# A change to a kernel

A Trainium2 kernel in Tile. Each change is traced through the code before it is run; then its result is given, and at the end why.

## The inputs

From the reference program:

~~~python
D_MODEL = 1024
BATCH = 1
SEQ = 512
DEPTH = 2
MLSTM_HEADS = 4
MLSTM_QK_DIM = 64
MLSTM_V_DIM = 128
MLSTM_CHUNK = 128
ATTN_HEADS = 8
ATTN_HEAD_DIM = 64
DILATED_BRANCHES = ((128, 1), (512, 4), (2048, 16))
ATTN_BLOCK = 128
REL_BUCKETS = 32
REL_MAX_DIST = 2048
CONV_CH = 512
CONV_K = 3
SGU_CH = 512
SGU_GROUPS = 4
SGU_GROUP_CH = SGU_CH // SGU_GROUPS
SGU_CHUNK = 128
D_FF = 2816
FFN_RES_W = 0.5
LN_EPS = 1e-5
DEEPNORM_ALPHA = (2 * DEPTH) ** 0.25
DEEPNORM_BETA = (8 * DEPTH) ** -0.25
N_EVEN = (DEPTH + 1) // 2
N_ODD = DEPTH // 2
MLSTM_QK_W = MLSTM_HEADS * MLSTM_QK_DIM
MLSTM_V_W = MLSTM_HEADS * MLSTM_V_DIM
ATTN_W = ATTN_HEADS * ATTN_HEAD_DIM
AB_SPLITS = (MLSTM_QK_W, MLSTM_QK_W, MLSTM_V_W, MLSTM_V_W, MLSTM_HEADS, MLSTM_HEADS, ATTN_W, ATTN_W, ATTN_W)
AB_IN_W = sum(AB_SPLITS)
AB_MIX_W = MLSTM_V_W + ATTN_W
CD_SPLITS = (CONV_CH, CONV_CH, CONV_CH, SGU_CH, SGU_CH)
CD_IN_W = sum(CD_SPLITS)
CD_MIX_W = CONV_CH + SGU_CH
_drawn_inputs = setup_inputs
def setup_inputs(seed: int = 0) -> dict:
    key = jax.random.key(seed)
    ks = jax.random.split(key, 24)
    f32 = jnp.float32
    D = D_MODEL
    def nrm(k, shape, s):
        return jax.random.normal(k, shape, f32) * s
    return {
        'x': nrm(ks[0], (BATCH, SEQ, D), 1.0),
        'c': nrm(ks[1], (BATCH, D), 1.0),
        'rel_bias': nrm(ks[2], (REL_BUCKETS, ATTN_HEADS), 0.5),
        'ada_w': nrm(ks[3], (DEPTH, D, 9 * D), 0.2 * D ** -0.5),
        'ada_b': nrm(ks[4], (DEPTH, 9 * D), 0.02),
        'ln_g': 1.0 + nrm(ks[5], (DEPTH, 3, D), 0.02),
        'ln_b': nrm(ks[6], (DEPTH, 3, D), 0.02),
        'ffn_w_gate': nrm(ks[7], (DEPTH, 2, D, D_FF), D ** -0.5),
        'ffn_w_up': nrm(ks[8], (DEPTH, 2, D, D_FF), D ** -0.5),
        'ffn_w_down': nrm(ks[9], (DEPTH, 2, D_FF, D), DEEPNORM_BETA * D_FF ** -0.5),
        'ab_w_in': nrm(ks[10], (N_EVEN, D, AB_IN_W), D ** -0.5),
        'ab_w_out': nrm(ks[11], (N_EVEN, AB_MIX_W, D), DEEPNORM_BETA * AB_MIX_W ** -0.5),
        'ab_b_igate': nrm(ks[12], (N_EVEN, MLSTM_HEADS), 0.1),
        'ab_b_fgate': jnp.linspace(3.0, 6.0, MLSTM_HEADS, dtype=f32)[None] + nrm(ks[13], (N_EVEN, MLSTM_HEADS), 0.1),
        'cd_w_in': nrm(ks[14], (N_ODD, D, CD_IN_W), D ** -0.5),
        'cd_w_out': nrm(ks[15], (N_ODD, CD_MIX_W, D), DEEPNORM_BETA * CD_MIX_W ** -0.5),
        'cd_conv_w': nrm(ks[16], (N_ODD, CONV_K, CONV_CH), CONV_K ** -0.5),
        'cd_conv_b': nrm(ks[17], (N_ODD, CONV_CH), 0.02),
        'cd_sgu_ln_g': 1.0 + nrm(ks[18], (N_ODD, SGU_GROUPS, SGU_GROUP_CH), 0.02),
        'cd_sgu_ln_b': nrm(ks[19], (N_ODD, SGU_GROUPS, SGU_GROUP_CH), 0.02),
        'cd_sgu_w': nrm(ks[20], (N_ODD, SGU_GROUPS, SGU_CHUNK, SGU_CHUNK), SGU_CHUNK ** -0.5),
        'cd_sgu_b': 1.0 + nrm(ks[21], (N_ODD, SGU_GROUPS, SGU_CHUNK), 0.1),
    }
def setup_inputs(seed=0):
    import zlib
    import numpy as np
    out = dict(_drawn_inputs(seed))
    spreads = {}
    factors = {'rel_bias': 2.685,
     'ab_b_igate': 3.179,
     'cd_conv_b': 8.0,
     'cd_sgu_ln_g': 8.0,
     'cd_sgu_ln_b': 8.0,
     'cd_sgu_b': 3.636}
    for name, (base, spread) in spreads.items():
        noise = np.random.default_rng([zlib.crc32(name.encode()), seed]).standard_normal(out[name].shape)
        drawn = base * np.exp(spread * noise) if base else spread * noise
        out[name] = jnp.asarray(drawn.astype(out[name].dtype))
    for name, factor in factors.items():
        out[name] = (out[name] * factor).astype(out[name].dtype)
    return out
~~~

## The kernel

This version passes the check below. Parts that the changes do not touch are left out, as marked.

~~~python
import math
from contextlib import ExitStack
import numpy as np
import concourse.bass as bass
import concourse.bacc as bacc
import concourse.tile as tile
from concourse import mybir
from concourse._compat import with_exitstack
from concourse.bass_utils import run_bass_kernel_spmd
F32 = mybir.dt.float32
F32R = mybir.dt.float32r
I32 = mybir.dt.int32
AF = mybir.ActivationFunctionType
ALU = mybir.AluOpType
AX = mybir.AxisListType
P = 128
D = 1024
S = 512
KT = D // P
DFF = 2816
NJ = DFF // P
CHUNKS = (6, 8, 8)
DEPTH = 2
ALPHA = (2 * DEPTH) ** 0.25
EPS = 1e-5
HALF = 256
RW = (0.5, 1.0, 0.5, 0.5, 1.0, 0.5)
NEG = -1.0e30
C_C = 0
C_ADAB = C_C
C_LNG = C_ADAB + 144
C_LNB = C_LNG + 48
C_CW = C_LNB + 48
C_CB = C_CW + 12
C_GB = C_CB + 4
C_N = C_GB + 1
K_ID = 0
K_ONE = 128
K_TRI = 256
K_N = 384
M_MSK = 0
M_SEL = 128
M_SEL2 = 640
M_N = 896
@with_exitstack
def tile_kernel(ctx, tc, prm, crow, cst, mst, oneh, relb, xin, adaw, wgu, wd6, wd8, abfm, abtm, abg, about, cdfm, cdtm, cdout,
                lnv, sguw, sgub, out):
    nc = tc.nc
    PS = bass.MemoryType.PSUM
    cp = ctx.enter_context(tc.tile_pool(name="cp", bufs=1))
    wp = ctx.enter_context(tc.tile_pool(name="wp", bufs=3))
    rp = ctx.enter_context(tc.tile_pool(name="rp", bufs=2))
    ap_ = ctx.enter_context(tc.tile_pool(name="ada", bufs=3))
    wk = ctx.enter_context(tc.tile_pool(name="wk", bufs=7))
    sm = ctx.enter_context(tc.tile_pool(name="sm", bufs=4))
    pm = ctx.enter_context(tc.tile_pool(name="pm", bufs=3, space=PS))
    pa = ctx.enter_context(tc.tile_pool(name="pa", bufs=3, space=PS))
    pb = ctx.enter_context(tc.tile_pool(name="pb", bufs=2, space=PS))
    dp = ctx.enter_context(tc.tile_pool(name="dp", bufs=1, space=bass.MemoryType.DRAM))
    V, A, T = nc.vector, nc.scalar, nc.tensor
    uid = [0]
    def nm(s):
        uid[0] += 1
        return f"{s}{uid[0]}"
    def W2(shape=(P, S), dt=F32):
        return wk.tile(list(shape), dt, tag="w2", name=nm("w2_"))
    def W1(shape=(P, HALF), dt=F32):
        return wk.tile(list(shape), dt, tag="w1", name=nm("w1_"), bufs=10)
    def SM(shape, dt=F32, tag="sm", bufs=4, pool=None):
        return (pool or sm).tile(list(shape), dt, tag=tag, name=nm("sm_"), bufs=bufs)
    def PM(shape=(P, S)):
        return pm.tile(list(shape), F32, tag="mm", name=nm("pm_"))
    def PA(shape=(P, S)):
        return pa.tile(list(shape), F32, tag="a", name=nm("pa_"))
    def PB(shape=(P, S)):
        return pb.tile(list(shape), F32, tag="b", name=nm("pb_"))
    prm_t = cp.tile([P, C_N], F32, name="prm_t", tag="prm_t")
    sc_t = cp.tile([P, D], F32, name="sc_t", tag="sc_t")
    cst_t = cp.tile([P, K_N], F32, name="cst_t", tag="cst_t")
    X = cp.tile([P, KT, S], F32, name="X", tag="X")
    XH = cp.tile([P, KT, S], F32R, name="XH", tag="XH")
    XL = cp.tile([P, KT, S], F32R, name="XL", tag="XL")
    ID = cst_t[:, K_ID:K_ID + P]
    ONE = cst_t[:, K_ONE:K_ONE + P]
    TRI = cst_t[:, K_TRI:K_TRI + P]
    mod = [cp.tile([P, 24], F32, name=f"mod{i}", tag=f"mod{i}") for i in range(6)]
    inv = cp.tile([P, P], F32, name="inv", tag="inv")
    def raw_unit(src, shape):
        raw = rp.tile([P] + shape, F32, tag="raw", name=nm("raw"))
        nc.sync.dma_start(raw, src)
        return raw
    def split(h, l, v):
        A.copy(h, v)
        V.tensor_tensor(out=l, in0=v, in1=h.bitcast(F32), op=ALU.subtract)
    def unit(src, shape, pool=None, tag="w"):
        raw = raw_unit(src, shape)
        pl = pool or wp
        h = pl.tile([P] + shape, F32R, tag=tag + "h", name=nm("wh"))
        l = pl.tile([P] + shape, F32R, tag=tag + "l", name=nm("wl"))
        n = shape[0]
        step = 1 if n <= 2 else n // 2
        for a in range(0, n, step):
            s = slice(a, a + step)
            split(h[:, s], l[:, s], raw[:, s])
        return h, l
    lastmm = []
    SCHED = mybir.DependencyInfo(mybir.DependencyClass.NoSync, mybir.DependencyReason.SCHED_ONLY)
    def mm3(ps, st, mv, first, last):
        T.matmul(ps, st[0], mv[0], start=first, stop=False)
        T.matmul(ps, st[0], mv[1], start=False, stop=False)
        x = T.matmul(ps, st[1], mv[0], start=False, stop=last)
        lastmm[:] = [x.ins.name if hasattr(x, "ins") else x.name]
    def ada_tile(i, t):
        l, s3 = divmod(i, 3)
        w = ap_.tile([P, D], F32, tag="aw", name=nm("aw"))
        ld = nc.sync.dma_start(w, adaw[l, s3 * 24 + t])
        if lastmm:
            tc.add_manual_dep(ld.ins if hasattr(ld, "ins") else ld, lastmm[0], SCHED, reason="not before its turn")
        c0 = C_ADAB + i * 24 + t
        V.tensor_tensor_reduce(out=w, in0=w, in1=sc_t, scale=1.0, scalar=prm_t[:, c0:c0 + 1], op0=ALU.mult, op1=ALU.add,
                               accum_out=mod[i][:, t:t + 1])
    scal = {}
    def ada_scalars(i):
        g = prm_t[:, C_LNG + (i - 1) * 8:C_LNG + i * 8]
        b = prm_t[:, C_LNB + (i - 1) * 8:C_LNB + i * 8]
        At = SM([P, 8], tag="At", bufs=2)
        Bt = SM([P, 8], tag="Bt", bufs=2)
        V.scalar_tensor_tensor(out=At, in0=mod[i][:, 8:16], scalar=1.0, in1=g, op0=ALU.add, op1=ALU.mult)
        V.scalar_tensor_tensor(out=Bt, in0=mod[i][:, 8:16], scalar=1.0, in1=b, op0=ALU.add, op1=ALU.mult)
        V.tensor_tensor(out=Bt, in0=Bt, in1=mod[i][:, 0:8], op=ALU.add)
        scal["A", i], scal["B", i] = At, Bt
        ag = SM([P, 8], tag="ag", bufs=2)
        ab = SM([P, 8], tag="ab", bufs=2)
        V.tensor_scalar(out=ag, in0=g, scalar1=ALPHA, scalar2=None, op0=ALU.mult)
        V.tensor_scalar(out=ab, in0=b, scalar1=ALPHA, scalar2=None, op0=ALU.mult)
        scal["ag", i], scal["ab", i] = ag, ab
    def ada_gate(i):
        Gt = SM([P, 8], tag="Gt", bufs=2)
        V.tensor_scalar(out=Gt, in0=mod[i][:, 16:24], scalar1=1.0, scalar2=RW[i], op0=ALU.add, op1=ALU.mult)
        scal["G", i] = Gt
    bg = []
    pend = []
    defer = []
    def step(q, n=1):
        for _ in range(n):
            if q:
                q.pop(0)()
    def flush(q):
        while q:
            q.pop(0)()
    FULL = slice(0, S)
    HA = slice(0, HALF)
    HB = slice(HALF, S)
    def rsqrt(v, n):
        h = SM([P, n], tag="nh")
        V.tensor_scalar(out=h, in0=v, scalar1=-0.5, scalar2=None, op0=ALU.mult)
        ib = SM([P, n], I32, tag="ni")
        V.tensor_scalar(out=ib, in0=v.bitcast(I32), scalar1=1, scalar2=None, op0=ALU.logical_shift_right)
        y0 = SM([P, n], I32, tag="ny")
        V.tensor_scalar(out=y0, in0=ib, scalar1=-1.0, scalar2=float(0x5F3759DF), op0=ALU.mult, op1=ALU.add)
# ... lines 161 to 169 left out
    def ln_stats(cs, zs):
        pmean = PA([P, HALF])
        T.matmul(pmean, inv, zs, start=True, stop=True)
# ... lines 173 to 182 left out
        V.tensor_tensor(out=sq[:, 0, :], in0=sq[:, 0, :], in1=sq[:, 1, :], op=ALU.add)
# ... lines 184 to 187 left out
        V.tensor_scalar(out=var, in0=pv, scalar1=EPS, scalar2=None, op0=ALU.add)
        r = rsqrt(var, 2)
        pr = PA([P, HALF])
        for t in range(2):
            R = SM([P, P], tag="R", bufs=2)
# ... lines 193 to 196 left out
        return rb
    def layer_norm(i, hh, zs):
        cs = slice(hh * HALF, (hh + 1) * HALF)
        st = {}
        def stats():
            st["rb"] = ln_stats(cs, zs)
        def modulate(k):
            t = W1()
            a, b = (scal[x, i + 1][:, k:k + 1] for x in "AB")
            V.scalar_tensor_tensor(out=t, in0=X[:, k, cs], scalar=a, in1=st["rb"], op0=ALU.mult, op1=ALU.mult)
            A.activation(XH[:, k, cs], t, AF.Identity, bias=b)
            V.scalar_tensor_tensor(out=XL[:, k, cs], in0=t, scalar=b, in1=XH[:, k, cs].bitcast(F32), op0=ALU.add, op1=ALU.subtract)
        def scale(k):
            V.scalar_tensor_tensor(out=X[:, k, cs], in0=X[:, k, cs], scalar=scal["ag", i + 1][:, k:k + 1], in1=st["rb"],
                                   op0=ALU.mult, op1=ALU.mult)
        def shift(k):
            A.activation(X[:, k, :], X[:, k, :], AF.Identity, bias=scal["ab", i + 1][:, k:k + 1])
        def final(k):
            g = prm_t[:, C_LNG + 40 + k:C_LNG + 41 + k]
            b = prm_t[:, C_LNB + 40 + k:C_LNB + 41 + k]
            V.scalar_tensor_tensor(out=X[:, k, cs], in0=X[:, k, cs], scalar=g, in1=st["rb"], op0=ALU.mult, op1=ALU.mult)
            A.activation(X[:, k, cs], X[:, k, cs], AF.Identity, bias=b)
            nc.sync.dma_start(out[:, k, cs], X[:, k, cs])
        if i == 5:
            return [stats] + [lambda k=k: final(k) for k in range(KT)]
        for k in range(KT):
            defer.append(lambda k=k: scale(k))
        if hh == 1:
            for k in range(KT):
                defer.append(lambda k=k: shift(k))
        return [stats] + [lambda k=k: modulate(k) for k in range(KT)]
    def resid(i, d, ps, cs):
        V.scalar_tensor_tensor(out=X[:, d, cs], in0=ps, scalar=scal["G", i][:, d:d + 1], in1=X[:, d, cs],
                               op0=ALU.mult, op1=ALU.add)
    def zsum(zs, d, cs):
        if d == 1:
            V.tensor_tensor(out=zs, in0=X[:, 0, cs], in1=X[:, 1, cs], op=ALU.add)
        elif d > 1:
            V.tensor_tensor(out=zs, in0=zs, in1=X[:, d, cs], op=ALU.add)
    def fm_group(w, sel, cs):
        ps = PM([P, cs.stop - cs.start])
        for k in range(KT):
            mm3(ps, (w[0][:, sel, k, :], w[1][:, sel, k, :]), (XH[:, k, cs], XL[:, k, cs]), k == 0, k == KT - 1)
        return ps
    def tm_group(ws, t):
        ps = PM()
        for k in range(KT):
            u, k4 = divmod(k, 4)
            ts_ = slice(t * P, (t + 1) * P)
            mm3(ps, (XH[:, k, ts_], XL[:, k, ts_]), (ws[u][0][:, k4, :], ws[u][1][:, k4, :]), k == 0, k == KT - 1)
        return ps
    def first_units(i):
        if i in (1, 4):
            tm, fm = (abtm[0], abfm) if i == 1 else (cdtm, cdfm)
            return [lambda u=u: unit(tm[u], [4, S]) for u in range(2)] + [lambda: unit(fm[0], [2, KT, P])]
        if i in FFN_OF:
            return [lambda j=j: unit(wgu[FFN_OF[i], j], [2, KT, P]) for j in range(3)]
        return []
    first = []
    def last_projection(i, group, freed):
        flush(bg)
        if i < 5:
            ada_scalars(i + 1)
            ada_gate(i + 1)
        nxt = first_units(i + 1)
        del first[:]
        zs = [W1(), W1()]
        for d in range(KT):
            group(d, HA)
            zsum(zs[0], d, HA)
        if None in freed and nxt:
            first.append(nxt.pop(0)())
        q = layer_norm(i, 0, zs[0])
        step(q)
        for d in range(KT):
            group(d, HB)
            zsum(zs[1], d, HB)
            step(q)
            if d in freed and nxt:
                first.append(nxt.pop(0)())
        pend.extend(layer_norm(i, 1, zs[1]))
    def ffn(i, f, hp):
        j0 = 0
        for c, n in enumerate(CHUNKS):
            hH = hp.tile([P, 8, S], F32R, tag="hH", name=nm("hH"), bufs=1)
            hL = hp.tile([P, 8, S], F32R, tag="hL", name=nm("hL"), bufs=1)
            def glu(pg, pu, jj, cs):
                ng = cs.stop - cs.start
                sg = (W1 if ng == HALF else W2)([P, ng])
                A.activation(sg, pg, AF.Silu)
                V.tensor_tensor(out=sg, in0=sg, in1=pu, op=ALU.mult)
                split(hH[:, jj, cs], hL[:, jj, cs], sg)
            def gu(w, jj, cs):
                pg = fm_group(w, 0, cs)
                pu = fm_group(w, 1, cs)
                glu(pg, pu, jj, cs)
# ... lines 293 to 315 left out
            def dn(w, d, cs):
                ps = PM([P, cs.stop - cs.start])
                for k in range(n):
                    mm3(ps, (w[0][:, d % 2, k, :], w[1][:, d % 2, k, :]), (hH[:, k, cs], hL[:, k, cs]), k == 0, k == n - 1)
                resid(i, d, ps, cs)
# ... lines 321 to 330 left out
    def mixer0(i, mp):
        def T8(shape, dt=F32):
            return mp.tile(list(shape), dt, tag="t8", name=nm("t8_"), bufs=7)
        def SX(shape, dt=F32, tag="sm", bufs=1):
            return SM(shape, dt, tag, bufs, mp)
        mst_t = mp.tile([P, M_N], F32, name="mst_t", tag="mst_t", bufs=1)
        nc.sync.dma_start(mst_t, mst)
        MSK = mst_t[:, M_MSK:M_MSK + P]
        def sel(h):
            return mst_t[0:4, M_SEL + h * P:M_SEL + (h + 1) * P]
        rb = SX([33, 8], tag="rb")
        nc.sync.dma_start(rb, relb)
        drow = dp.tile([8, P, 640], F32, name="drow", tag="drow")
# ... lines 344 to 351 left out
        mv = T8([P, 4, 4, 130])
        V.memset(mv[:, :, :, 128:130], 1.0)
        mqk = T8([P, 2, 2, S])
        mq, mk = mqk[:, 0], mqk[:, 1]
        def v_evac(t, ps):
            V.tensor_copy(mv[:, t, :, 0:P], ps.rearrange("p (h d) -> p h d", h=4))
        wv, wq = first[0:2], first[2]
# ... lines 359 to 362 left out
        for s_ in range(2):
# ... lines 364 to 375 left out
        for s_ in range(2):
            A.copy(mq[:, s_, HB], fm_group(wq, s_, HB))
        wkk = unit(abfm[1], [2, KT, P])
        for s_ in range(2):
            A.mul(mk[:, s_, :], fm_group(wkk, s_, FULL), 0.125)
        pgt = PB([P, 4, 36])
        for c in range(4):
# ... lines 383 to 390 left out
        V.tensor_scalar(out=t1, in0=gf, scalar1=-1.0, scalar2=None, op0=ALU.mult)
        V.tensor_tensor(out=t2, in0=t1, in1=gf, op=ALU.min)
        A.activation(t2, t2, AF.Exp)
        A.activation(t2, t2, AF.Ln, bias=1.0)
        V.tensor_scalar(out=t1, in0=gf, scalar1=0.0, scalar2=None, op0=ALU.min)
        V.tensor_tensor(out=lf, in0=t1, in1=t2, op=ALU.subtract)
        pc = PB([P, 16])
        T.matmul(pc, TRI, lf.rearrange("p c h -> p (c h)"), start=True, stop=True)
        cum = SX([P, 4, 4], tag="cum")
        V.tensor_copy(cum, pc.rearrange("p (c h) -> p c h", c=4))
        ac = SX([P, 4, 4], tag="ac")
        V.tensor_tensor(out=ac, in0=gi, in1=cum, op=ALU.subtract)
# ... lines 403 to 407 left out
        par = PA([4, S])
# ... lines 409 to 412 left out
        Mr = W2([4, S])
        m = SX([4, 5], tag="m")
        V.memset(m[:, 0:1], 0.0)
        dc = SX([4, 4], tag="dc")
# ... lines 417 to 422 left out
        V.tensor_tensor(out=dc, in0=m[:, 0:4], in1=me, op=ALU.subtract)
        md = SX([4, 2, 4, 4], tag="md")
        for n, r in ((0, m[:, 0:4]), (1, me)):
            V.tensor_tensor(out=md[:, n], in0=r.unsqueeze(2).to_broadcast([4, 4, 4]),
                            in1=ID[0:4, 0:4].unsqueeze(1).to_broadcast([4, 4, 4]), op=ALU.mult)
        pt = PB([P, 3, 4, 4])
        for c in range(4):
            T.transpose(pt[:, 0, c, :], Mr[:, c * P:(c + 1) * P], ID[0:4, 0:4])
        T.matmul(pt[:, 1:3], ONE[0:4, :], md, start=True, stop=True)
        wint = SX([P, 4, 4], tag="wint")
        V.tensor_copy(wint, pt[:, 0])
        mt = SX([P, 4, 4], tag="mt")
        V.tensor_tensor(out=mt, in0=cum, in1=wint, op=ALU.add)
        V.tensor_tensor(out=wint, in0=pt[:, 1], in1=wint, op=ALU.subtract)
        wst = SX([P, 4, 4], tag="wst")
        V.tensor_tensor(out=wst, in0=ac, in1=pt[:, 2], op=ALU.subtract)
# ... lines 439 to 441 left out
        A.activation(emt, mt, AF.Exp, scale=-1.0)
        pd = PB([P, 2, 4])
        for g in range(2):
            T.matmul(pd[:, g, :], mst_t[0:4, M_SEL2 + g * P:M_SEL2 + (g + 1) * P], dc, start=True, stop=True)
        dec = SX([P, 2, 4], tag="dec")
        A.activation(dec, pd, AF.Exp)
        haT = T8([P, 4, S])
        Cs = SX([P, 2, 130], tag="Cs")
        for c in range(4):
# ... lines 451 to 454 left out
            E = W2([P, 2, 2, P])
# ... lines 456 to 459 left out
            num = []
            for e in range(2):
# ... lines 462 to 466 left out
                pn = PB([P, 2, 130])
                for g in range(2):
                    T.matmul(pn[:, g, :], E[:, e, g, :], mv[:, c, 2 * g + e, :], start=True, stop=True)
                num.append(W1([P, 2, 130]))
                if c:
# ... lines 472 to 474 left out
                    ti = W1([P, 2, 130])
                    for g in range(2):
                        h = 2 * g + e
                        A.mul(ti[:, g, :], pi[:, g, :], wint[:, c, h:h + 1])
                    V.tensor_tensor(out=num[e], in0=pn, in1=ti, op=ALU.add)
                else:
                    V.tensor_copy(num[e], pn)
            if c < 3:
                pk = PB([P, 2, P])
                for g in range(2):
                    T.transpose(pk[:, g, :], mk[:, g, s], ID)
                kw = W1([P, 4, 64])
                for h in range(4):
                    V.tensor_scalar(out=kw[:, h, :], in0=pk[:, h // 2, (h % 2) * 64:(h % 2) * 64 + 64],
                                    scalar1=wst[:, c, h:h + 1], scalar2=None, op0=ALU.mult)
                for g in range(2):
                    pC = PB([P, 2, 130])
                    for e in range(2):
                        T.matmul(pC[:, e, :], kw[:, 2 * g:2 * g + 2, :].rearrange("p a b -> p (a b)"),
                                 mv[:, c, 2 * g + e, :], start=True, stop=True)
                    for e in range(2):
                        r = slice(e * 64, e * 64 + 64)
                        if c == 0:
                            V.tensor_copy(Cs[r, g, :], pC[r, e, :])
                        else:
                            V.scalar_tensor_tensor(out=Cs[r, g, :], in0=Cs[r, g, :], scalar=dec[r, g, c:c + 1],
                                                   in1=pC[r, e, :], op0=ALU.mult, op1=ALU.add)
# ... lines 502 to 509 left out
            ht = W2([P, 4, P])
            for h in range(4):
                V.tensor_scalar(out=ht[:, h, :], in0=num[h % 2][:, h // 2, 0:P], scalar1=rd[:, h:h + 1], scalar2=None, op0=ALU.mult)
            pt2 = PA([P, 4, P])
            for h in range(4):
                T.transpose(pt2[:, h, :], ht[:, h, :], ID)
            A.copy(haT[:, :, s], pt2)
        aq = T8([P, 4, S])
        ak = T8([P, 4, S])
        av = T8([P, 4, S])
        for pr_ in range(2):
            w = unit(abfm[2 + pr_], [2, KT, P])
            for s_ in range(2):
                A.mul(aq[:, 2 * pr_ + s_, :], fm_group(w, s_, FULL), -0.125)
            step(bg, 2)
            w = unit(abfm[4 + pr_], [2, KT, P])
            for s_ in range(2):
                A.copy(ak[:, 2 * pr_ + s_, :], fm_group(w, s_, FULL))
            step(bg, 2)
        wv = [unit(abtm[1, u], [4, S]) for u in range(2)]
        for t in range(4):
            A.copy(av[:, t, :], tm_group(wv, t))
            step(bg, 1)
        def attention(qb, yb):
            n = (qb + 1) * P
            l8 = SX([P, 8], tag="l8", bufs=2)
            po = PM([P, 8, 64])
            for h in range(8):
                r = slice((h % 2) * 64, (h % 2) * 64 + 64)
                U = W2([P, n])
                a0 = drow[h:h + 1, 0:1, 0:1]
                nc.sync.dma_start(U, bass.AP(a0.tensor, a0.offset + 127 + S - n, [[639, P], [1, n]]))
                ps = PA([P, n])
                T.matmul(ps, aq[r, h // 2, qb * P:(qb + 1) * P], ak[r, h // 2, 0:n], start=True, stop=True)
                nmx = SX([P, 1], tag="nmx", bufs=4)
                V.tensor_tensor_reduce(out=U, in0=ps, in1=U, scale=1.0, scalar=3.0e38, op0=ALU.add, op1=ALU.min, accum_out=nmx)
                A.activation(U, U, AF.Exp, bias=nmx, scale=-1.0, accum_out=l8[:, h:h + 1])
                ptp = PB([P, n])
                for kb in range(qb + 1):
                    T.transpose(ptp[:, kb * P:(kb + 1) * P], U[:, kb * P:(kb + 1) * P], ID)
                pts = W2([P, n])
                if h % 2:
                    A.copy(pts, ptp)
                else:
                    V.tensor_copy(pts, ptp)
                for kb in range(qb + 1):
                    T.matmul(po[:, h, :], pts[:, kb * P:(kb + 1) * P], av[:, kb, h * 64:(h + 1) * 64], start=kb == 0, stop=kb == qb)
            rl = SX([P, 8], tag="rl", bufs=2)
            V.reciprocal(rl, l8)
            hts = W2([P, 8, 64])
            V.tensor_tensor(out=hts, in0=po, in1=rl.unsqueeze(2).to_broadcast([P, 8, 64]), op=ALU.mult)
            pt2 = PA([P, 4, P])
            hv = hts.rearrange("p a b -> p (a b)")
            for k in range(4):
                T.transpose(pt2[:, k, :], hv[:, k * P:(k + 1) * P], ID)
            s = slice((qb % 2) * P, (qb % 2 + 1) * P)
            f = W2([P, 4, P])
            A.copy(f, pt2)
            split(yb[:, 0, :, s], yb[:, 1, :, s], f)
        yb = []
        for hh in range(2):
            yb.append(T8([P, 2, 4, HALF], F32R))
            for b in range(2):
                attention(2 * hh + b, yb[hh])
        yaH = T8([P, 4, S], F32R)
        yaL = T8([P, 4, S], F32R)
        for pr_ in range(2):
            w = unit(abfm[6 + pr_], [2, KT, P])
            for s_ in range(2):
                k = 2 * pr_ + s_
                sg = W2()
                A.activation(sg, fm_group(w, s_, FULL), AF.Sigmoid)
                V.tensor_tensor(out=sg, in0=sg, in1=haT[:, k, :], op=ALU.mult)
                split(yaH[:, k, :], yaL[:, k, :], sg)
            step(bg, 2)
        flush(defer)
        def group(ws, d, cs, yh, yl):
            g, e = divmod(d, 4)
            ps = PM([P, cs.stop - cs.start])
            for k in range(4):
                mm3(ps, (ws[g][0][:, e, k, :], ws[g][1][:, e, k, :]), (yh(k), yl(k)), k == 0, k == 3)
            resid(i, d, ps, cs)
        ws0 = [unit(about[0, g], [4, 4, P]) for g in range(2)]
        for d in range(KT):
            group(ws0, d, FULL, lambda k: yaH[:, k, :], lambda k: yaL[:, k, :])
            step(bg)
        ws1 = [unit(about[1, g], [4, 4, P]) for g in range(2)]
        last_projection(i, lambda d, cs: group(ws1, d, cs, lambda k: yb[cs.start // HALF][:, 0, k, :],
                                               lambda k: yb[cs.start // HALF][:, 1, k, :]), (None, 3, 7))
    def mixer1(i, mp):
        def T8(shape, dt=F32):
            return mp.tile(list(shape), dt, tag="t8", name=nm("t8_"), bufs=5)
        lnb_t = mp.tile([P, 2, S], F32, name="lnb_t", tag="lnb_t", bufs=1)
        nc.sync.dma_start(lnb_t, lnv.partition_broadcast(P))
        wsT = mp.tile([P, 4, P], F32, name="wsT", tag="wsT", bufs=1)
        nc.sync.dma_start(wsT, sguw)
        sb = mp.tile([1, 4, P], F32, name="sb", tag="sb", bufs=1)
        nc.sync.dma_start(sb, sgub)
        V.tensor_tensor(out=wsT, in0=wsT, in1=TRI.unsqueeze(1).to_broadcast([P, 4, P]), op=ALU.mult)
        u = T8([P, 4, S])
        v = T8([P, 4, S])
        ydH, ydL = (T8([P, 4, S], F32R) for _ in range(2))
        def v_norm(t, ps):
            A.activation(v[:, t, :], ps, AF.Gelu_apprx_tanh)
            st = SM([P, 4, 6], tag="bst", bufs=2)
# ... lines 615 to 626 left out
        wv, wu = first[0:2], first[2]
        step(pend)
        for hh, cs in ((0, HA), (1, HB)):
# ... lines 630 to 636 left out
        for s_ in range(2):
# ... lines 638 to 648 left out
        for pr_ in range(2):
# ... lines 650 to 670 left out
        ws = [unit(cdout[g], [2, KT, P], **({} if g < 3 else dict(pool=mp, tag="d"))) for g in range(4)]
        def group(d, cs):
            w, e = ws[d // 2], d % 2
            ps = PM([P, HALF])
            for n, k in enumerate((4, 5, 6, 7, 0, 1, 2, 3)):
                yh, yl = (ycH, ycL) if k < 4 else (ydH, ydL)
                mm3(ps, (w[0][:, e, k, :], w[1][:, e, k, :]), (yh[:, k % 4, cs], yl[:, k % 4, cs]), n == 0, n == KT - 1)
            resid(i, d, ps, cs)
        last_projection(i, group, (1, 3, 5))
    def start(glu, hp):
        pss = [[PM(), PM()], [PM(), PA()], [PA(), PA()]]
        A1 = SM([P, 8], tag="A1", bufs=1)
        ws = []
        for j in range(3):
            ws.append((rp.tile([P, 2, KT, P], F32, tag="raw", name=nm("raw")) if j < 2 else
                       hp.tile([P, 2, KT, P], F32, tag="dh", name=nm("raw")),
                       wp.tile([P, 2, KT, P], F32R, tag="wh", name=nm("wh")), wp.tile([P, 2, KT, P], F32R, tag="wl", name=nm("wl"))))
        def weights(b):
            s = slice(b * 4, b * 4 + 4)
            for j in range(3):
                nc.sync.dma_start(ws[j][0][:, :, s, :], wgu[0, j][:, :, s, :])
            return [lambda j=j: split(ws[j][1][:, :, s, :], ws[j][2][:, :, s, :], ws[j][0][:, :, s, :]) for j in range(3)]
        def ada2(k):
            ada_tile(0, k)
            ada_tile(0, 8 + k)
            V.tensor_scalar(out=A1[:, k:k + 1], in0=mod[0][:, 8 + k:9 + k], scalar1=1.0, scalar2=None, op0=ALU.add)
# ... lines 697 to 721 left out
    FFN_OF = {0: 0, 2: 1, 3: 2, 5: 3}
    for t in range(16, 24):
        bg.append(lambda t=t: ada_tile(0, t))
    bg.append(lambda: ada_gate(0))
    for i in range(6):
# ... lines 727 to 729 left out
        with tc.tile_pool(name=f"ph{i}", bufs=1 if i in (1, 4) else 2) as php:
# ... lines 731 to 737 left out
def _constants():
    c = np.zeros((P, K_N), np.float32)
    p = np.arange(P)
    c[:, K_ID:K_ID + P] = np.eye(P)
    c[:, K_ONE:K_ONE + P] = 1.0
    c[:, K_TRI:K_TRI + P] = p[:, None] <= p[None, :]
    m = np.zeros((P, M_N), np.float32)
    m[:, M_MSK:M_MSK + P] = np.where(p[:, None] <= p[None, :], 0.0, -NEG)
    for h in range(4):
        m[h, M_SEL + h * P:M_SEL + (h + 1) * P] = 1.0
        m[h, M_SEL2 + h * 64:M_SEL2 + h * 64 + 64] = 1.0
    return c, m
def _distances():
    dist = 511 - np.arange(640)
    d = np.maximum(dist, 0)
    f = np.float32
    large = 16 + (np.log(np.maximum(d, 1).astype(f) / f(16)) / f(math.log(2048 / 16)) * f(16)).astype(np.int32)
    bucket = np.where(d < 16, d, np.minimum(large, 31))
    n = (d <= 128).astype(int) + (d % 4 == 0) + (d % 16 == 0)
    n = np.where(dist < 0, 0, n)
    o = np.zeros((33, 640), f)
    o[bucket, np.arange(640)] = 1.0
    o[32] = np.where(n > 0, np.log(np.maximum(n, 1)), NEG)
    return o
def kernel(**inputs):
    a = {k: np.asarray(v) for k, v in inputs.items()}
    asc = np.ascontiguousarray
    def cols(v):
        v = v.reshape(v.shape[:-1] + (-1, P))
        return asc(np.moveaxis(v, -1, 0)).reshape(P, -1)
    def pairs(w, idx):
        w = w.reshape(w.shape[0] // P, P, w.shape[1] // P, P)
        return asc(w[:, :, np.asarray(idx)].transpose(2, 1, 3, 0, 4))
    def moving(w):
        return w.reshape(2, 4, P, S).transpose(0, 2, 1, 3)
# ... lines 773 to 787 left out
    abfm = pairs(tiles, [[0, 1], [2, 3], [4, 5], [6, 7], [8, 9], [10, 11], [12, 13], [14, 15]])
    abtm = np.stack([moving(w[:, 512:1024]), moving(w[:, 2568:3080])])
# ... lines 790 to 792 left out
    about = a["ab_w_out"][0].reshape(2, 4, P, 2, 4, P).transpose(0, 3, 2, 4, 1, 5)
# ... lines 794 to 806 left out
    for name, v in host.items():
        v = asc(v)
        arrays[f"in_{name}"] = v
        args.append(nc.dram_tensor(f"in_{name}", v.shape, mybir.dt.from_np(v.dtype), kind="ExternalInput").ap())
    args.append(nc.dram_tensor("out_y", (P, KT, S), F32, kind="ExternalOutput").ap())
# ... lines 812 to 817 left out
~~~

## The check

Each version is built for the chip and then run in the instruction-level simulator with its race detector on. The run must end, and the outputs must be finite and agree with the reference within bounds. A version can fail by a data race, a semaphore race, a deadlock, NaN or inf, wrong values, a read of memory that it has not written, or a refusal by the build. The simulator fills memory that was never written with NaN and refuses most reads of bytes that still belong to an earlier tile. Tile gives a tile its slot at its first write; tiles of one tag take their slots in the order in which the code first writes them, while other ready work may be reordered; a deadlock over slots is found when the kernel is built.

## Change 1, to the kernel above

~~~diff
--- before.py
+++ after.py
@@ -40,8 +40,7 @@
 K_N = 384
 M_MSK = 0
 M_SEL = 128
-M_SEL2 = 640
-M_N = 896
+M_N = 384
 @with_exitstack
 def tile_kernel(ctx, tc, prm, crow, cst, mst, oneh, relb, xin, adaw, wgu, wd6, wd8, abfm, abtm, abg, about, cdfm, cdtm, cdout,
                 lnv, sguw, sgub, out):
@@ -148,6 +147,58 @@
     def flush(q):
         while q:
             q.pop(0)()
+    filler = []
+    def fill(us):
+        while filler and us > 0:
+            f, n = filler.pop(0)
+            f()
+            us -= n * 0.64
+    def products(jobs, then=()):
+        makes = [m for j in jobs for m in j[0]]
+        ws = {}
+        def ensure(n):
+            for x in range(n + 1):
+                if x not in ws:
+                    if x < len(makes):
+                        ws[x] = makes[x]()
+                    elif x - len(makes) < len(then):
+                        ws[x] = then[x - len(makes)]()
+        pieces = []
+        u = 0
+        for units, groups in jobs:
+            own = range(u, u + len(units))
+            pieces.append((lambda u=u: ensure(u + 2), 0))
+            for g in groups:
+                pieces += g(lambda own=own: [ws[x] for x in own])
+            u += len(units)
+        return pieces
+    def fm_pieces(sel, evac):
+        def group(ws):
+            st = {}
+            def piece(k0):
+                if k0 == 0:
+                    st["ps"] = PM()
+                w, ps = ws()[0], st["ps"]
+                for k in (k0, k0 + 1):
+                    mm3(ps, (w[0][:, sel, k, :], w[1][:, sel, k, :]), (XH[:, k, :], XL[:, k, :]), k == 0, k == KT - 1)
+                if k0 == KT - 2:
+                    evac(ps)
+            return [(lambda k0=k0: piece(k0), 2) for k0 in range(0, KT, 2)]
+        return group
+    def tm_pieces(t, evac):
+        def group(ws):
+            st = {}
+            def piece(k0):
+                if k0 == 0:
+                    st["ps"] = PM()
+                ts_ = slice(t * P, (t + 1) * P)
+                for k in (k0, k0 + 1):
+                    w = ws()[k // 4]
+                    mm3(st["ps"], (XH[:, k, ts_], XL[:, k, ts_]), (w[0][:, k % 4, :], w[1][:, k % 4, :]), k == 0, k == KT - 1)
+                if k0 == KT - 2:
+                    evac(st["ps"])
+            return [(lambda k0=k0: piece(k0), 2) for k0 in range(0, KT, 2)]
+        return group
     FULL = slice(0, S)
     HA = slice(0, HALF)
     HB = slice(HALF, S)
@@ -337,7 +388,7 @@
         nc.sync.dma_start(mst_t, mst)
         MSK = mst_t[:, M_MSK:M_MSK + P]
         def sel(h):
-            return mst_t[0:4, M_SEL + h * P:M_SEL + (h + 1) * P]
+            return ID[0:4, h:h + 1].to_broadcast([4, P])
         rb = SX([33, 8], tag="rb")
         nc.sync.dma_start(rb, relb)
         drow = dp.tile([8, P, 640], F32, name="drow", tag="drow")
@@ -378,6 +429,26 @@
         wkk = unit(abfm[1], [2, KT, P])
         for s_ in range(2):
             A.mul(mk[:, s_, :], fm_group(wkk, s_, FULL), 0.125)
+        aq = T8([P, 4, S])
+        ak = T8([P, 4, S])
+        av = T8([P, 4, S])
+        def after(f, n=1):
+            def evac(ps):
+                f(ps)
+                step(bg, n)
+            return evac
+        def q_out(k):
+            return lambda ps: A.mul(aq[:, k, :], ps, -0.125)
+        def k_out(k):
+            return lambda ps: A.copy(ak[:, k, :], ps)
+        def v_out(t):
+            return lambda ps: A.copy(av[:, t, :], ps)
+        def fm_job(n, out_, k):
+            return [lambda: unit(abfm[n], [2, KT, P])], [fm_pieces(s_, after(out_(k + s_), 1)) for s_ in range(2)]
+        filler.extend(products(
+            [fm_job(2, q_out, 0), fm_job(4, k_out, 0), fm_job(3, q_out, 2), fm_job(5, k_out, 2),
+             ([lambda u=u: unit(abtm[1, u], [4, S]) for u in range(2)], [tm_pieces(t, after(v_out(t))) for t in range(4)])]))
+        fill(1.2)
         pgt = PB([P, 4, 36])
         for c in range(4):
             T.transpose(pgt[:, c, :], gr[:, c * P:(c + 1) * P], ID[0:36, 0:36])
@@ -394,6 +465,7 @@
         A.activation(t2, t2, AF.Ln, bias=1.0)
         V.tensor_scalar(out=t1, in0=gf, scalar1=0.0, scalar2=None, op0=ALU.min)
         V.tensor_tensor(out=lf, in0=t1, in1=t2, op=ALU.subtract)
+        fill(5.0)
         pc = PB([P, 16])
         T.matmul(pc, TRI, lf.rearrange("p c h -> p (c h)"), start=True, stop=True)
         cum = SX([P, 4, 4], tag="cum")
@@ -405,12 +477,13 @@
             T.matmul(pf[:, c:c + 1], lf[:, c, :], ONE[:, 0:1], start=True, stop=True)
         fc = SX([4, 4], tag="fc")
         V.tensor_copy(fc, pf)
+        fill(1.2)
         par = PA([4, S])
         for c in range(4):
             T.transpose(par[:, c * P:(c + 1) * P], ac[:, c, :], ID)
         ar = W2([4, S])
         V.tensor_copy(ar, par)
-        Mr = W2([4, S])
+        Mr = mp.tile([4, S], F32, name="Mr", tag="Mr", bufs=1)
         m = SX([4, 5], tag="m")
         V.memset(m[:, 0:1], 0.0)
         dc = SX([4, 4], tag="dc")
@@ -425,6 +498,7 @@
         for n, r in ((0, m[:, 0:4]), (1, me)):
             V.tensor_tensor(out=md[:, n], in0=r.unsqueeze(2).to_broadcast([4, 4, 4]),
                             in1=ID[0:4, 0:4].unsqueeze(1).to_broadcast([4, 4, 4]), op=ALU.mult)
+        fill(4.0)
         pt = PB([P, 3, 4, 4])
         for c in range(4):
             T.transpose(pt[:, 0, c, :], Mr[:, c * P:(c + 1) * P], ID[0:4, 0:4])
@@ -442,63 +516,72 @@
         A.activation(emt, mt, AF.Exp, scale=-1.0)
         pd = PB([P, 2, 4])
         for g in range(2):
-            T.matmul(pd[:, g, :], mst_t[0:4, M_SEL2 + g * P:M_SEL2 + (g + 1) * P], dc, start=True, stop=True)
+            T.matmul(pd[:, g, :], mst_t[0:4, M_SEL + g * P:M_SEL + (g + 1) * P], dc, start=True, stop=True)
         dec = SX([P, 2, 4], tag="dec")
         A.activation(dec, pd, AF.Exp)
         haT = T8([P, 4, S])
         Cs = SX([P, 2, 130], tag="Cs")
-        for c in range(4):
+        Es = {}
+        def intra(c):
             s = slice(c * P, (c + 1) * P)
             pbm = PA([P, 4, P])
             for h in range(4):
                 T.matmul(pbm[:, h, :], sel(h), Mr[:, s], start=True, stop=True)
-            E = W2([P, 2, 2, P])
+            E = Es[c] = W2([P, 2, 2, P])
             for h in range(4):
                 V.scalar_tensor_tensor(out=E[:, h % 2, h // 2, :], in0=pbm[:, h, :], scalar=ac[:, c, h:h + 1], in1=MSK,
                                        op0=ALU.subtract, op1=ALU.max)
             A.activation(E, E, AF.Exp, scale=-1.0)
-            num = []
             for e in range(2):
                 r = slice(e * 64, e * 64 + 64)
                 pS = PA([P, 2, P])
                 for g in range(2):
                     T.matmul(pS[:, g, :], mk[r, g, s], mq[r, g, s], start=True, stop=True)
                 V.tensor_tensor(out=E[:, e], in0=pS, in1=E[:, e], op=ALU.mult)
-                pn = PB([P, 2, 130])
-                for g in range(2):
-                    T.matmul(pn[:, g, :], E[:, e, g, :], mv[:, c, 2 * g + e, :], start=True, stop=True)
+        kws = {}
+        def keys(c):
+            pk = PB([P, 2, P])
+            for g in range(2):
+                T.transpose(pk[:, g, :], mk[:, g, c * P:(c + 1) * P], ID)
+            kw = kws[c] = W1([P, 4, 64])
+            V.tensor_tensor(out=kw, in0=pk.rearrange("p g (e d) -> p (g e) d", e=2), in1=wst[:, c, :].unsqueeze(2).to_broadcast([P, 4, 64]),
+                            op=ALU.mult)
+        def state(c):
+            kw = kws.pop(c)
+            for g in range(2):
+                pC = PB([P, 2, 130])
+                for e in range(2):
+                    T.matmul(pC[:, e, :], kw[:, 2 * g:2 * g + 2, :].rearrange("p a b -> p (a b)"),
+                             mv[:, c, 2 * g + e, :], start=True, stop=True)
+                for e in range(2):
+                    r = slice(e * 64, e * 64 + 64)
+                    if c == 0:
+                        V.tensor_copy(Cs[r, g, :], pC[r, e, :])
+                    else:
+                        V.scalar_tensor_tensor(out=Cs[r, g, :], in0=Cs[r, g, :], scalar=dec[r, g, c:c + 1],
+                                               in1=pC[r, e, :], op0=ALU.mult, op1=ALU.add)
+        hts = {}
+        def outputs(c):
+            s = slice(c * P, (c + 1) * P)
+            E = Es.pop(c)
+            num = []
+            for e in range(2):
+                r = slice(e * 64, e * 64 + 64)
                 num.append(W1([P, 2, 130]))
                 if c:
                     pi = PB([P, 2, 130])
                     for g in range(2):
                         T.matmul(pi[:, g, :], mq[r, g, s], Cs[r, g, :], start=True, stop=True)
-                    ti = W1([P, 2, 130])
                     for g in range(2):
                         h = 2 * g + e
-                        A.mul(ti[:, g, :], pi[:, g, :], wint[:, c, h:h + 1])
-                    V.tensor_tensor(out=num[e], in0=pn, in1=ti, op=ALU.add)
+                        A.mul(num[e][:, g, :], pi[:, g, :], wint[:, c, h:h + 1])
+                pn = PB([P, 2, 130])
+                for g in range(2):
+                    T.matmul(pn[:, g, :], E[:, e, g, :], mv[:, c, 2 * g + e, :], start=True, stop=True)
+                if c:
+                    V.tensor_tensor(out=num[e], in0=num[e], in1=pn, op=ALU.add)
                 else:
                     V.tensor_copy(num[e], pn)
-            if c < 3:
-                pk = PB([P, 2, P])
-                for g in range(2):
-                    T.transpose(pk[:, g, :], mk[:, g, s], ID)
-                kw = W1([P, 4, 64])
-                for h in range(4):
-                    V.tensor_scalar(out=kw[:, h, :], in0=pk[:, h // 2, (h % 2) * 64:(h % 2) * 64 + 64],
-                                    scalar1=wst[:, c, h:h + 1], scalar2=None, op0=ALU.mult)
-                for g in range(2):
-                    pC = PB([P, 2, 130])
-                    for e in range(2):
-                        T.matmul(pC[:, e, :], kw[:, 2 * g:2 * g + 2, :].rearrange("p a b -> p (a b)"),
-                                 mv[:, c, 2 * g + e, :], start=True, stop=True)
-                    for e in range(2):
-                        r = slice(e * 64, e * 64 + 64)
-                        if c == 0:
-                            V.tensor_copy(Cs[r, g, :], pC[r, e, :])
-                        else:
-                            V.scalar_tensor_tensor(out=Cs[r, g, :], in0=Cs[r, g, :], scalar=dec[r, g, c:c + 1],
-                                                   in1=pC[r, e, :], op0=ALU.mult, op1=ALU.add)
             dn = SX([P, 4], tag="dn", bufs=2)
             for e in range(2):
                 de = dn[:, e::2]
@@ -507,95 +590,159 @@
             V.tensor_tensor(out=dn, in0=dn, in1=emt[:, c, :], op=ALU.max)
             rd = SX([P, 4], tag="rd", bufs=2)
             V.reciprocal(rd, dn)
-            ht = W2([P, 4, P])
-            for h in range(4):
-                V.tensor_scalar(out=ht[:, h, :], in0=num[h % 2][:, h // 2, 0:P], scalar1=rd[:, h:h + 1], scalar2=None, op0=ALU.mult)
+            ht = hts[c] = W2([P, 2, 2, P])
+            for e in range(2):
+                V.tensor_tensor(out=ht[:, :, e, :], in0=num[e][:, :, 0:P], in1=rd[:, e::2].unsqueeze(2).to_broadcast([P, 2, P]), op=ALU.mult)
+        def turn(c):
+            ht = hts.pop(c)
             pt2 = PA([P, 4, P])
             for h in range(4):
-                T.transpose(pt2[:, h, :], ht[:, h, :], ID)
-            A.copy(haT[:, :, s], pt2)
-        aq = T8([P, 4, S])
-        ak = T8([P, 4, S])
-        av = T8([P, 4, S])
-        for pr_ in range(2):
-            w = unit(abfm[2 + pr_], [2, KT, P])
-            for s_ in range(2):
-                A.mul(aq[:, 2 * pr_ + s_, :], fm_group(w, s_, FULL), -0.125)
-            step(bg, 2)
-            w = unit(abfm[4 + pr_], [2, KT, P])
-            for s_ in range(2):
-                A.copy(ak[:, 2 * pr_ + s_, :], fm_group(w, s_, FULL))
-            step(bg, 2)
-        wv = [unit(abtm[1, u], [4, S]) for u in range(2)]
-        for t in range(4):
-            A.copy(av[:, t, :], tm_group(wv, t))
-            step(bg, 1)
-        def attention(qb, yb):
+                T.transpose(pt2[:, h, :], ht[:, h // 2, h % 2, :], ID)
+            A.copy(haT[:, :, c * P:(c + 1) * P], pt2)
+        intra(0)
+        keys(0)
+        fill(2.5)
+        intra(1)
+        state(0)
+        fill(2.5)
+        for c in range(4):
+            if c < 2:
+                keys(c + 1)
+            outputs(c)
+            fill(2.5)
+            if c < 2:
+                intra(c + 2)
+                state(c + 1)
+            fill(2.5)
+            turn(c)
+        fill(1e9)
+        yb = [T8([P, 2, 4, HALF], F32R)]
+        yaH = T8([P, 4, S], F32R)
+        yaL = T8([P, 4, S], F32R)
+        at = {}
+        def bias(j):
+            qb, h = divmod(j, 8)
             n = (qb + 1) * P
-            l8 = SX([P, 8], tag="l8", bufs=2)
-            po = PM([P, 8, 64])
-            for h in range(8):
-                r = slice((h % 2) * 64, (h % 2) * 64 + 64)
-                U = W2([P, n])
-                a0 = drow[h:h + 1, 0:1, 0:1]
-                nc.sync.dma_start(U, bass.AP(a0.tensor, a0.offset + 127 + S - n, [[639, P], [1, n]]))
-                ps = PA([P, n])
-                T.matmul(ps, aq[r, h // 2, qb * P:(qb + 1) * P], ak[r, h // 2, 0:n], start=True, stop=True)
-                nmx = SX([P, 1], tag="nmx", bufs=4)
-                V.tensor_tensor_reduce(out=U, in0=ps, in1=U, scale=1.0, scalar=3.0e38, op0=ALU.add, op1=ALU.min, accum_out=nmx)
-                A.activation(U, U, AF.Exp, bias=nmx, scale=-1.0, accum_out=l8[:, h:h + 1])
-                ptp = PB([P, n])
-                for kb in range(qb + 1):
-                    T.transpose(ptp[:, kb * P:(kb + 1) * P], U[:, kb * P:(kb + 1) * P], ID)
-                pts = W2([P, n])
-                if h % 2:
-                    A.copy(pts, ptp)
-                else:
-                    V.tensor_copy(pts, ptp)
-                for kb in range(qb + 1):
-                    T.matmul(po[:, h, :], pts[:, kb * P:(kb + 1) * P], av[:, kb, h * 64:(h + 1) * 64], start=kb == 0, stop=kb == qb)
-            rl = SX([P, 8], tag="rl", bufs=2)
-            V.reciprocal(rl, l8)
-            hts = W2([P, 8, 64])
-            V.tensor_tensor(out=hts, in0=po, in1=rl.unsqueeze(2).to_broadcast([P, 8, 64]), op=ALU.mult)
+            U = W2([P, n])
+            a0 = drow[h:h + 1, 0:1, 0:1]
+            nc.sync.dma_start(U, bass.AP(a0.tensor, a0.offset + 127 + S - n, [[639, P], [1, n]]))
+            at["U", j] = U
+        def scores(j):
+            qb, h = divmod(j, 8)
+            n = (qb + 1) * P
+            if h == 0:
+                at["l", qb] = SX([P, 8], tag="l8", bufs=2)
+            r = slice((h % 2) * 64, (h % 2) * 64 + 64)
+            U = at["U", j]
+            ps = PA([P, n])
+            T.matmul(ps, aq[r, h // 2, qb * P:(qb + 1) * P], ak[r, h // 2, 0:n], start=True, stop=True)
+            nmx = SX([P, 1], tag="nmx", bufs=4)
+            V.tensor_tensor_reduce(out=U, in0=ps, in1=U, scale=1.0, scalar=3.0e38, op0=ALU.add, op1=ALU.min, accum_out=nmx)
+            A.activation(U, U, AF.Exp, bias=nmx, scale=-1.0, accum_out=at["l", qb][:, h:h + 1])
+        def weights(j):
+            qb, h = divmod(j, 8)
+            n = (qb + 1) * P
+            U = at.pop(("U", j))
+            ptp = PB([P, n])
+            for kb in range(qb + 1):
+                T.transpose(ptp[:, kb * P:(kb + 1) * P], U[:, kb * P:(kb + 1) * P], ID)
+            pts = at["p", j] = W2([P, n])
+            if h % 2:
+                A.copy(pts, ptp)
+            else:
+                V.tensor_copy(pts, ptp)
+        def values(j):
+            qb, h = divmod(j, 8)
+            if h == 0:
+                at["o", qb] = PM([P, 8, 64])
+            po, pts = at["o", qb], at.pop(("p", j))
+            for kb in range(qb + 1):
+                T.matmul(po[:, h, :], pts[:, kb * P:(kb + 1) * P], av[:, kb, h * 64:(h + 1) * 64], start=kb == 0, stop=kb == qb)
+            if h == 7:
+                rl = SX([P, 8], tag="rl", bufs=2)
+                V.reciprocal(rl, at.pop(("l", qb)))
+                o = at["h", qb] = W2([P, 8, 64])
+                V.tensor_tensor(out=o, in0=at.pop(("o", qb)), in1=rl.unsqueeze(2).to_broadcast([P, 8, 64]), op=ALU.mult)
+        def turn2(qb):
             pt2 = PA([P, 4, P])
-            hv = hts.rearrange("p a b -> p (a b)")
+            hv = at.pop(("h", qb)).rearrange("p a b -> p (a b)")
             for k in range(4):
                 T.transpose(pt2[:, k, :], hv[:, k * P:(k + 1) * P], ID)
             s = slice((qb % 2) * P, (qb % 2 + 1) * P)
+            if qb == 2:
+                yb.append(T8([P, 2, 4, HALF], F32R))
             f = W2([P, 4, P])
             A.copy(f, pt2)
-            split(yb[:, 0, :, s], yb[:, 1, :, s], f)
-        yb = []
-        for hh in range(2):
-            yb.append(T8([P, 2, 4, HALF], F32R))
-            for b in range(2):
-                attention(2 * hh + b, yb[hh])
-        yaH = T8([P, 4, S], F32R)
-        yaL = T8([P, 4, S], F32R)
-        for pr_ in range(2):
-            w = unit(abfm[6 + pr_], [2, KT, P])
-            for s_ in range(2):
-                k = 2 * pr_ + s_
+            split(yb[qb // 2][:, 0, :, s], yb[qb // 2][:, 1, :, s], f)
+        def gate_out(k):
+            def evac(ps):
                 sg = W2()
-                A.activation(sg, fm_group(w, s_, FULL), AF.Sigmoid)
+                A.activation(sg, ps, AF.Sigmoid)
                 V.tensor_tensor(out=sg, in0=sg, in1=haT[:, k, :], op=ALU.mult)
                 split(yaH[:, k, :], yaL[:, k, :], sg)
-            step(bg, 2)
-        flush(defer)
+            return evac
         def group(ws, d, cs, yh, yl):
             g, e = divmod(d, 4)
             ps = PM([P, cs.stop - cs.start])
             for k in range(4):
                 mm3(ps, (ws[g][0][:, e, k, :], ws[g][1][:, e, k, :]), (yh(k), yl(k)), k == 0, k == 3)
             resid(i, d, ps, cs)
-        ws0 = [unit(about[0, g], [4, 4, P]) for g in range(2)]
+        def out_a(d):
+            def pieces(ws):
+                def f():
+                    group(ws(), d, FULL, lambda k: yaH[:, k, :], lambda k: yaL[:, k, :])
+                    step(bg, 2)
+                return [(f, 4)]
+            return pieces
+        ws1 = {}
+        zs = [W1(), W1()]
+        def out_b(d, hh):
+            group(ws1[0], d, (HA, HB)[hh], lambda k: yb[hh][:, 0, k, :], lambda k: yb[hh][:, 1, k, :])
+            zsum(zs[hh], d, (HA, HB)[hh])
+        def out_b0(d):
+            def pieces(ws):
+                def f():
+                    ws1[0] = ws()
+                    out_b(d, 0)
+                return [(f, 2)]
+            return pieces
+        nxt = first_units(i + 1)
+        del first[:]
+        def first0():
+            first.append(nxt.pop(0)())
+        flush(defer)
+        filler.extend(products(
+            [fm_job(6, gate_out, 0), fm_job(7, gate_out, 2),
+             ([lambda g=g: unit(about[0, g], [4, 4, P]) for g in range(2)], [out_a(d) for d in range(KT)]),
+             ([lambda g=g: unit(about[1, g], [4, 4, P]) for g in range(2)], [out_b0(d) for d in range(KT)])], [first0]))
+        bias(0)
+        bias(1)
+        for j in range(32 + 4):
+            if j + 2 < 32:
+                bias(j + 2)
+            if j < 32:
+                scores(j)
+            if 2 <= j < 34:
+                weights(j - 2)
+            if 3 <= j < 35:
+                values(j - 3)
+            if j >= 11 and (j - 11) % 8 == 0 and j < 35:
+                turn2((j - 11) // 8)
+            if j < 32:
+                fill(1.5)
+        turn2(3)
+        fill(1e9)
+        flush(bg)
+        ada_scalars(i + 1)
+        ada_gate(i + 1)
+        q = layer_norm(i, 0, zs[0])
+        step(q)
         for d in range(KT):
-            group(ws0, d, FULL, lambda k: yaH[:, k, :], lambda k: yaL[:, k, :])
-            step(bg)
-        ws1 = [unit(about[1, g], [4, 4, P]) for g in range(2)]
-        last_projection(i, lambda d, cs: group(ws1, d, cs, lambda k: yb[cs.start // HALF][:, 0, k, :],
-                                               lambda k: yb[cs.start // HALF][:, 1, k, :]), (None, 3, 7))
+            out_b(d, 1)
+            step(q)
+            if d in (3, 7):
+                first.append(nxt.pop(0)())
+        pend.extend(layer_norm(i, 1, zs[1]))
     def mixer1(i, mp):
         def T8(shape, dt=F32):
             return mp.tile(list(shape), dt, tag="t8", name=nm("t8_"), bufs=5)
@@ -744,8 +891,7 @@
     m = np.zeros((P, M_N), np.float32)
     m[:, M_MSK:M_MSK + P] = np.where(p[:, None] <= p[None, :], 0.0, -NEG)
     for h in range(4):
-        m[h, M_SEL + h * P:M_SEL + (h + 1) * P] = 1.0
-        m[h, M_SEL2 + h * 64:M_SEL2 + h * 64 + 64] = 1.0
+        m[h, M_SEL + h * 64:M_SEL + h * 64 + 64] = 1.0
     return c, m
 def _distances():
     dist = 511 - np.arange(640)
~~~

### Trace

1. Hunks in order.
 - `M_SEL2` is dropped and `M_SEL` (128..384) takes its data; `M_N` = 384.
 - `filler`, `fill`, `products`, `fm_pieces`, `tm_pieces` are added (tag "mm", unit tags "wh"/"wl"/"raw").
 - `sel(h)` becomes a broadcast column of `ID`.
 - `aq`, `ak`, `av` (tag "t8", 7 slots) move up and are produced by filler pieces.
 - `fill` calls are added; `Mr` leaves tag "w2" for its own tag.
 - The mLSTM chunk loop is split into `intra`, `keys`, `state`, `outputs`, `turn` (tags "w2", "w1", "a", "b", tile `Cs`).
 - Attention is split into `bias`, `scores`, `weights`, `values`, `turn2`; the gates and the output projection become filler (`yaH`, `yaL`, `yb`, `zs`).
 - `last_projection` is unrolled at the end of `mixer0`.
 - The host constant loses one selector block.

2. Constants. The host writes `m[h, M_SEL + h * 64:M_SEL + h * 64 + 64]`. For h = 3 this ends at 128 + 256 = 384 = `M_N`. The `pd` matmul reads 128..256 and 256..384, the same values that `M_SEL2` held. `sel(h)` is `ID[0:4, h:h + 1]`, one-hot at partition h, repeated over 128 columns, so the product still copies row h of `Mr` to all partitions. It is an SBUF operand on partitions 0..3. The Trainium skill does not restrict a repeated column here; its column-step condition is for fast weight load, which excludes fp32. The values agree.

3. Unit slots: can `ensure(u + 2)` need a fourth buffer of `wp`? In the first `products` call, units 0..3 have one job each and 4, 5 share one. The job at u = 1 makes unit 3 after unit 0's last piece; the job at u = 4 asks for 6, which does not exist and `then` is empty. In the second call, job u = 2 makes 4 when 0 and 1 are finished, and job u = 4 makes 6 (`first0`) when 2 and 3 are finished. Three live units at most.

4. Tag "w2" in attention, 7 slots. At a middle trip j = 11, `bias(13)` meets U9..U12, the probabilities of head 8 and the `o` tile of block 0: six, and the new U makes seven. `weights(9)` reads U9 before writing its own tile, `values(8)` frees the other, and `turn2(0)` then takes `f`. A gate's `sg` comes after `weights` and `values` of the trip, when four U tiles and one probability tile remain. No cycle over slots follows.

5. Tag "t8", 7 slots. `mv`, `mqk`, `aq`, `ak`, `av`, `haT` are six. After the chunk loop `mv` and `mqk` have no more readers. `yaH`, `yaL` and `yb[0]` then bring the live count to 7. `yb[1]` is first written in `turn2(2)` at j = 27 and can take the slot of `haT`; the gates that read `haT` are counted in step 8 and end at j = 7. That closes.

6. Rearranged products. `keys` multiplies `pk.rearrange("p g (e d) -> p (g e) d", e=2)` by `wst[:, c, :]`, so head h = 2g + e takes `wst[:, c, h]`, as before. `ht[:, g, e, :]` takes `num[e][:, g]` times `rd[:, e::2]` at g, again head 2g + e, and `turn` reads `ht[:, h // 2, h % 2, :]`. Each VectorE `tensor_tensor` here has at most one PSUM input, which the Trainium skill's PSUM page requires. These hold.

7. Does `outputs(c)` read the state of chunks before c only? Formerly, iteration c read `Cs` and only then updated it with chunk c.
 - Before the loop: `state(0)` copies chunk 0 into `Cs`.
 - c = 0: `outputs(0)` skips `Cs`; then `state(c + 1)` is `state(1)`, so `Cs` holds chunks 0 and 1, scaled by `dec[r, g, 1:2]`.
 - c = 1: `outputs(1)` runs `T.matmul(pi[:, g, :], mq[r, g, s], Cs[r, g, :], ...)` on chunks 0 and 1, where chunk 0 alone is due. Then `state(2)` runs.
 - c = 2: `outputs(2)` reads chunks 0, 1 and 2, one too many.
 - c = 3: chunks 0..2, which is right.
 Tile keeps this program order through the tile's dependencies, so chunks 1 and 2 of `haT` are finite but wrong. Chunk 1's keys enter both through `pn` and through `pi`, without the causal mask in the latter. This is a wrong-values fault on every schedule.

8. Does the filler write and read `yb[0]` in a safe order? `out_b0` calls `out_b(d, 0)`, whose `group` reads `yb[hh][:, 0, k, :]` and `yb[hh][:, 1, k, :]`, all 256 columns of `yb[0]`. Writers are `split(yb[qb // 2][:, 0, :, s], ...)` in `turn2(0)`, columns 0..127, and `turn2(1)`, columns 128..255. The condition `(j - 11) % 8 == 0` puts them at j = 11 and j = 19.
 Filler at j = 0 is empty after `fill(1e9)`, then holds: ensure, 8 pieces of job 6, ensure, 8 pieces of job 7, ensure, 8 `out_a`, ensure, 8 `out_b0`. Ensures cost 0. Each trip with j < 32 calls `fill(1.5)`.
 - j = 0: ensure, piece (1.5 - 1.28 = 0.22), piece (-1.06). Two pieces per trip.
 - j = 0..3 finish job 6; j = 4..7 finish job 7, so `haT` is free by j = 8.
 - j = 8: ensure, one `out_a` (4 * 0.64 = 2.56, leaving -1.06). One per trip; j = 8..15 finish all eight.
 - j = 16: ensure, then `out_b0` d = 0 and d = 1 (1.28 each).
 - j = 17: d = 2, 3. j = 18: d = 4, 5. j = 19: `turn2(1)` first, then d = 6, 7.
 So at j = 16 the matmul reads columns 128..255 of `yb[0]` three trips before the code writes them.

9. Can anything reorder the read behind the write? Tile records dependencies in the order of the code: the read at j = 16 comes first, so the later write in `turn2(1)` waits for that read, not the reverse. The tile already has its slot from `turn2(0)` at j = 11, so the build need not object. The other half of each of those rows has no writer under the name `yb[0]`. The slot is either one left by an earlier tile (such as `mv` or `mqk`) or one never used in this phase. In the first case the bytes still belong to that earlier tile; in the second nothing wrote them for this tile. The left-out lines contain no writer of `yb`, since it is created inside the printed text after the loop.

10. Remaining places. `zs[0]` is summed in order d = 0..7 and passed to `layer_norm(i, 0, zs[0])` after `fill(1e9)`. `flush(defer)` stands before any `resid` of this mixer. In the last loop `out_b(d, 1)` reads `yb[1]` after `turn2(3)`, so that half is complete. Nothing further is found there.

11. Forecast. Two faults are certain on every schedule: the state updated one chunk too early, seen only when the outputs are compared, and the six `out_b0` products at j = 16..18 that read 128 columns of `yb[0]` not yet written. The second is met during the run, at the first such matmul, and stops it before any comparison. The likeliest first failure is a read of memory that was never written or still holds another tile's data; a report as NaN, or as wrong values, is the lesser possibility.

Verdict before the run: it reads memory that it has not written, or goes out of bounds (chance of passing: 2 in 100).

### Result

The version read memory that it had not written, or went out of bounds.

~~~text
RuntimeError: Attempt to read data for sbuf tensor t8_498_3860 (id: 366) accessed memory that's potentially conflicting with
  - t8_316_2738 (line 384, id: 254)
~~~

## Trying a fix

Steps 8 and 9: `t8_498_3860` is `yb[0]`; `t8_316_2738`, allocated at line 384, `T8`'s body, is the slot's earlier tile, likely `mv` or `mqk`. The eight `out_b0` pieces must queue after `turn2(1)`. Step 7's early `state(c + 1)` is mended too.

~~~diff
--- before.py
+++ after.py
@@ -613,5 +613,6 @@
             if c < 2:
                 intra(c + 2)
-                state(c + 1)
+            if 0 < c < 3:
+                state(c)
             fill(2.5)
             turn(c)
@@ -675,4 +676,6 @@
             A.copy(f, pt2)
             split(yb[qb // 2][:, 0, :, s], yb[qb // 2][:, 1, :, s], f)
+            if qb == 1:
+                filler.extend(late)
         def gate_out(k):
             def evac(ps):
@@ -712,8 +715,10 @@
             first.append(nxt.pop(0)())
         flush(defer)
-        filler.extend(products(
+        pieces = products(
             [fm_job(6, gate_out, 0), fm_job(7, gate_out, 2),
              ([lambda g=g: unit(about[0, g], [4, 4, P]) for g in range(2)], [out_a(d) for d in range(KT)]),
-             ([lambda g=g: unit(about[1, g], [4, 4, P]) for g in range(2)], [out_b0(d) for d in range(KT)])], [first0]))
+             ([lambda g=g: unit(about[1, g], [4, 4, P]) for g in range(2)], [out_b0(d) for d in range(KT)])], [first0])
+        late = pieces[-KT:]
+        filler.extend(pieces[:-KT])
         bias(0)
         bias(1)
~~~

The eight pieces enter the queue only after both halves of `yb[0]` are written, whatever `fill` spends; the preceding ensure still makes units 5 and 6 within three `wp` buffers. `state(1)` and `state(2)` now follow the outputs that need the older `Cs`. Two `kw` tiles live together, well within ten "w1" slots as far as printed. A slot or value fault in left-out lines remains the main risk, so a pass is likely but not sure. Chance of passing: 83 in 100.

The patched version passed the check.

The pass bears out both repairs together; neither repair ran alone, and the patched version was not run on a chip. The patch cures the fault: `late` joins `filler` only after `turn2(1)`, whatever the pacing. By the step 8 counts, `filler` then stands empty after the ensure at j = 16 until j = 19. Calling the earlier tile `mv` or `mqk` stays an inference.

## Why change 1 failed

The rule comes from the stated check: most reads are refused while the bytes still belong to an earlier tile. Before the change, code order protected these lines: both `attention` blocks of each half finished before any projection read `yb`.

A chip's values would be wrong too (not run): six products, d = 0..5, would use stale bytes, since Tile makes the later write wait for the read.

The trace in hindsight. Step 8 decided it, and its counts recompute. Step 9 is false in "has no writer under the name `yb[0]`": `turn2(1)` writes those columns, only later, as step 8 itself says.

The message settles step 9's open choice: the bytes belonged to an earlier tile, not to a slot never used.

The other fault, in step 7, holds by the code; no run shows its effect alone.

To carry over. Where a change issues queued work by a time budget, run the budget by hand to the trip at which each consumer is issued, and compare that with the trip that writes the last part of the tile it reads.
